# A change to a kernel

A Trainium2 kernel in Tile. Each change is traced through the code before it is run; then its result is given, and at the end why.

## The inputs

From the reference program:

~~~python
D_MODEL = 1024
BATCH = 1
SEQ = 512
DEPTH = 1
DEC_BATCH = 1
DEC_SEQ = 64
PAST_LEN = 512
CHUNK = 64
HEAD_DIM = 64
N_HEADS = D_MODEL // HEAD_DIM
RWKV_W = N_HEADS * HEAD_DIM
LORA_W = 64
LORA_A = 64
LORA_G = 128
SHIFT_W = 3 * RWKV_W + LORA_W + LORA_A + LORA_G
GMLP_W = D_MODEL
GMLP_CHUNK = 128
GMLP_GC = 128
GMLP_GROUPS = GMLP_W // GMLP_GC
IN_W = SHIFT_W + 2 * GMLP_W + 2 * D_MODEL
D_FF = -(-8 * D_MODEL // (3 * 256)) * 256
RMS_EPS = 1e-6
GN_EPS = 64e-5
LN_EPS = 1e-5
kernel_name = "rwkv7_gmlp_griffin_merge_stream_step"
_drawn_inputs = setup_inputs
def setup_inputs(seed: int = 0) -> dict:
    key = jax.random.key(seed)
    ks = jax.random.split(key, 32)
    nrm = lambda k, shape, s: jax.random.normal(k, shape, jnp.float32) * s
    L = DEPTH
    return {
        "x_prompt": nrm(ks[0], (BATCH, SEQ, D_MODEL), 1.0),
        "x_sample": nrm(ks[1], (DEC_BATCH, DEC_SEQ, D_MODEL), 1.0),
        "state_shift": nrm(ks[2], (L, DEC_BATCH, 1, SHIFT_W), 1.0),
        "state_wkv": nrm(ks[3], (L, DEC_BATCH, N_HEADS, HEAD_DIM, HEAD_DIM), 0.1),
        "g_pre_mix": 1.0 + nrm(ks[4], (L, D_MODEL), 0.05),
        "w_in": nrm(ks[5], (L, D_MODEL, IN_W), D_MODEL ** -0.5),
        "mu_shift": jax.random.uniform(ks[6], (L, SHIFT_W), jnp.float32),
        "w0": jax.random.uniform(ks[7], (L, RWKV_W), jnp.float32, -4.0, -0.5),
        "w_lora_w": nrm(ks[8], (L, LORA_W, RWKV_W), 0.5 * LORA_W ** -0.5),
        "a0": nrm(ks[9], (L, RWKV_W), 0.1),
        "w_lora_a": nrm(ks[10], (L, LORA_A, RWKV_W), 0.5 * LORA_A ** -0.5),
        "w_lora_g": nrm(ks[11], (L, LORA_G, RWKV_W), LORA_G ** -0.5),
        "k_k": 0.85 + nrm(ks[12], (L, RWKV_W), 0.05),
        "k_a": 1.0 + nrm(ks[13], (L, RWKV_W), 0.05),
        "r_k": nrm(ks[14], (L, N_HEADS, HEAD_DIM), 0.1),
        "gn_g": 1.0 + nrm(ks[15], (L, RWKV_W), 0.05),
        "gn_b": nrm(ks[16], (L, RWKV_W), 0.01),
        "ln_v_g": 1.0 + nrm(ks[17], (L, GMLP_W), 0.05),
        "ln_v_b": nrm(ks[18], (L, GMLP_W), 0.01),
        "w_spatial": nrm(ks[19], (L, GMLP_GROUPS, GMLP_CHUNK, GMLP_CHUNK), GMLP_CHUNK ** -0.5),
        "b_spatial": 1.0 + nrm(ks[20], (L, GMLP_GROUPS, GMLP_CHUNK), 0.05),
        "w_proj_a": nrm(ks[21], (L, RWKV_W, D_MODEL), RWKV_W ** -0.5),
        "w_proj_b": nrm(ks[22], (L, GMLP_W, D_MODEL), GMLP_W ** -0.5),
        "w_o": nrm(ks[23], (L, D_MODEL, D_MODEL), D_MODEL ** -0.5),
        "g_post_mix": 1.0 + nrm(ks[24], (L, D_MODEL), 0.05),
        "g_pre_ffn": 1.0 + nrm(ks[25], (L, D_MODEL), 0.05),
        "w_gate": nrm(ks[26], (L, D_MODEL, D_FF), D_MODEL ** -0.5),
        "w_up": nrm(ks[27], (L, D_MODEL, D_FF), D_MODEL ** -0.5),
        "w_down": nrm(ks[28], (L, D_FF, D_MODEL), D_FF ** -0.5),
        "g_post_ffn": 1.0 + nrm(ks[29], (L, D_MODEL), 0.05),
    }
def setup_inputs(seed=0):
    import zlib
    import numpy as np
    out = dict(_drawn_inputs(seed))
    spreads = {}
    factors = {'gn_g': 3.276, 'gn_b': 27.933, 'ln_v_b': 5.817, 'b_spatial': 2.839}
    for name, (base, spread) in spreads.items():
        noise = np.random.default_rng([zlib.crc32(name.encode()), seed]).standard_normal(out[name].shape)
        drawn = base * np.exp(spread * noise) if base else spread * noise
        out[name] = __import__('jax').numpy.asarray(drawn.astype(out[name].dtype))
    for name, factor in factors.items():
        out[name] = (out[name] * factor).astype(out[name].dtype)
    return out
~~~

## The kernel

This version passes the check below. Parts that the changes do not touch are left out, as marked.

~~~python
import numpy as np
import concourse.bass as bass
from concourse import mybir
F32 = mybir.dt.float32
F32R = mybir.dt.float32r
ACT = mybir.ActivationFunctionType
ALU = mybir.AluOpType
AX = mybir.AxisListType
PSUM = bass.MemoryType.PSUM
P = 128
D = 1024
TS = 64
TP = 512
T = TS + TP
HALF = T // 2
NH = 16
HD = 64
NPAIR = NH // 2
NCH = T // 64
# ... lines 20 to 22 left out
KD = D // P
RMS_EPS = 1e-6
GN_EPS = 64e-5
LN_EPS = 1e-5
CDEC = float(np.exp(-0.5))
WB = 3
HPO = 3000
TCKW = dict(schedule_with_timeline_sim=True)
F0 = 3
OAE = (0, 0, 0, 0, 0, 0, 0, 0)
# ... lines 33 to 42 stand in the diff
VEC = {}
_n = 0
for _name, _w in (
    ("g_pre_mix", 8), ("mu", 26), ("w0", 8), ("a0", 8), ("k_k", 8), ("k_a", 8), ("r_k", 8),
    ("gn_g", 8), ("gn_b", 8), ("g_post_mix", 8), ("g_pre_ffn", 8), ("g_post_ffn", 8), ("shift", 26), ("ln_g", 8), ("ln_b", 8),
):
    VEC[_name] = _n
    _n += _w
NVEC = _n
SB = 16
NU = 2 * (64 // SB) * 10
# ... lines 54 to 67 left out
def host_layout(a):
    a = {k: np.asarray(v) for k, v in a.items()}
    x = np.concatenate([a["x_sample"][0], a["x_prompt"][0]], 0)
    o = {"xT": x.T.reshape(KD, P, T).transpose(1, 0, 2)}
# ... lines 72 to 82 left out
    parts = [a["g_pre_mix"], a["mu_shift"], a["w0"], a["a0"], a["k_k"], a["k_a"], a["r_k"], a["gn_g"], a["gn_b"],
# ... lines 84 to 87 left out
    lo = np.stack([np.concatenate([ww, ww]), np.concatenate([wa, wa]), wg])
    o["w_lora"] = lo.reshape(3, P, NPAIR, P).transpose(2, 1, 0, 3)
    o["rows"] = np.concatenate([a["ln_v_g"], a["ln_v_b"], a["b_spatial"].reshape(1, -1)], 0)
# ... lines 91 to 94 left out
OUTS = {
    "yT": (KD, P, T),
# ... lines 97 to 99 left out
    "vn_s": (TS, D),
}
def host_outputs(o):
    y = np.asarray(o["yT"]).reshape(D, T).T
# ... lines 104 to 110 left out
class Weave:
    def __init__(self):
        self.now, self.rows = 0.0, P
        self.events = {}
        self.banks = [0.0] * 4
        self.items, self.queue, self.cur = [], [], None
    def signal(self, *ev):
        self.events[ev] = self.now
# ... lines 119 to 130 left out
    def load_next(self):
# ... lines 132 to 136 left out
        if it is not None:
            self.items.remove(it)
            self.queue.append([it, it[1](), False])
# ... lines 140 to 146 left out
    def convert(self, i=0, **kw):
        if self.queue and not self.queue[i][2]:
            it, raw, _ = self.queue[i]
            self.queue[i][1:] = it[2](raw, **kw), True
    def begin(self):
        if not self.queue:
            return None
        it, w, _ = self.queue.pop(0)
# ... lines 155 to 158 left out
    def run(self, *streams):
        waits = {s: 0.0 for s in streams}
        while waits if streams else True:
            go, first = None, None
            for s in waits:
                t = self.ready(waits[s])
                if t is not None and t <= self.now:
                    go = s
                    break
                if t is not None:
                    first = t if first is None else min(first, t)
            if go is not None:
# ... lines 171 to 176 left out
            if self.cur is None:
                self.cur = self.begin()
            if self.cur is not None:
# ... lines 180 to 185 left out
            if first is None:
                assert not streams, "no stream can go on"
                return
            self.now = first
def layer(tc, I, O):
    from contextlib import ExitStack
    nc = tc.nc
    pe, dve, act, pool, sp = nc.tensor, nc.vector, nc.scalar, nc.gpsimd, nc.sync
    f = lambda t: t.bitcast(F32)
    def mk(name, **kw):
# ... lines 196 to 202 stand in the diff
    vec = cp.tile([P, NVEC], F32, name="vec")
    ident = cst[:, C_ID:C_ID + P]
    bones = cst[:, C_ONES:C_ONES + P]
    mask = cst[:, C_MASK:C_MASK + P]
    one = cst[:, C_ONE:C_ONE + 1]
    low = cst[:, C_LOW:C_LOW + 1]
# ... lines 209 to 217 stand in the diff
    def mmul(out, lhsT, rhs, **kw):
        n = 1
        for d in rhs.shape[1:]:
            n *= d
        rows = lhsT.shape[0]
        if rows != clk.rows:
            clk.now += 0.12
            clk.rows = rows
        if rhs.dtype == F32R:
            clk.now += 0.011 + n / 2400
        elif rows == P:
            clk.now += max(n, P) / 600
        else:
            clk.now += n / 2000 if rows == 64 else 0.037 if rows == 32 else 0.02
        return pe.matmul(out, lhsT, rhs, **kw)
# ... lines 233 to 235 left out
    def wraw(src):
        raw = wp.tile([P, KD * P], F32, tag="raw", bufs=2, name="raw")
        sp.dma_start(raw[:, :src.shape[1]], src)
        return raw, src.shape[1]
    def wsplit(rawc, pin=False, own=None):
        raw, cols = rawc
        hi, lo = own or [wp.tile([P, KD * P], F32R, tag=tag, bufs=WB, name=tag) for tag in ("whi", "wlo")]
        keep = tc.keep_in_program_order if pin else lambda ins: ins
        keep(act.activation(hi[:, :cols], raw[:, :cols], ACT.Copy))
        for c0 in range(0, cols, 512):
            c1 = min(c0 + 512, cols)
            keep(pool.tensor_tensor(lo[:, c0:c1], raw[:, c0:c1], f(hi[:, c0:c1]), ALU.subtract))
        return hi, lo
    def wload(src):
        return wsplit(wraw(src))
    def wblock(wsrc, kts=KD):
        return [wload(wsrc[:, k * P:min(k + KD, kts) * P]) for k in range(0, kts, KD)]
    def ahead(todo):
        raws, done = [], {}
        def load():
            if todo:
                key, src, own = todo.pop(0)
                raws.append((key, wraw(src), own))
        def split_next(n=1):
            for _ in range(n):
                if raws:
                    key, raw, own = raws.pop(0)
                    done.setdefault(key, []).append(wsplit(raw, pin=True, own=own and own()))
                    load()
        load()
        return done, load, split_next
    def mm(outs, wb, xh, xl, k, kts, halves=(0, 1), cut=HALF):
        hi, lo = wb[k // KD]
        ws = slice((k % KD) * P, (k % KD + 1) * P)
        for n, (w, x) in enumerate(((hi, xh), (hi, xl), (lo, xh))):
            for h in halves:
                mmul(outs[h], w[:, ws], x[k][:, h * cut:(cut, T)[h]], start=k == 0 and n == 0, stop=k == kts - 1 and n == 2)
    def split(p, src, name, scale=None, eng=dve):
        hi = p.tile([P, T], F32R, tag=name + "h", bufs=1, name=name + "h")
        lo = p.tile([P, T], F32R, tag=name + "l", bufs=1, name=name + "l")
        if scale is None:
            act.activation(hi, src, ACT.Copy)
            eng.tensor_tensor(lo, src, f(hi), ALU.subtract)
        else:
            act.activation(hi, src, ACT.Copy, scale=scale)
            dve.scalar_tensor_tensor(lo, src, scale, f(hi), ALU.mult, ALU.subtract)
# ... lines 282 to 288 stand in the diff
            if more is not None:
                mmul(s[:, j:j + 1], more[:, t0:t0 + P], one, start=False, stop=True)
            clk.now += 0.1
        dve.tensor_scalar(m[:, 0:n], s[:, 0:n], 1.0 / D, RMS_EPS, ALU.mult, ALU.add)
        pool.tensor_tensor(out[:, 0:n], m[:, 0:n], mhalf[:, 0:n], ALU.pow)
    chalf = cp.tile([P, 1], F32, name="chalf")
    dve.memset(chalf, 0.5)
    mhalf = cp.tile([P, 10], F32, name="mhalf")
    dve.memset(mhalf, -0.5)
# ... lines 298 to 303 left out
    EV = [{"hp": p_} for p_ in range(NPAIR)]
    lat = lambda n, p_: LAT.get(f"{n}@{p_}", LAT[n])
    R = {}
    def until(*ev):
        while ev not in clk.events:
            yield True
    def item(need, srcs, body):
        return (need, lambda: [wraw(src) for src in srcs], lambda raws, pin=True: [wsplit(r, pin=pin) for r in raws], body)
    def project(blk, done, need=None, after=()):
        def body(ws):
            held = []
            for h in range(2):
                ps = psd("pj")[:, 0:HALF]
                for k in range(KD):
                    mm({h: ps}, ws, hh, hl, k, KD, halves=(h,))
                    yield
                held.append((h, ps))
                while h == 1 and any(ev not in clk.events for ev in after):
                    yield True
                while held and all(ev in clk.events for ev in after):
                    done(*held.pop(0))
        return item(need, [I["w_in"][blk]], body)
    def shift_block(name, base, p_):
        take = []
        def done(h, ps):
            if h == 0:
                take.append(Shifted(base + p_, name))
            EV[p_][name] = take[0](h, ps)
# ... lines 332 to 338 stand in the diff
            if h == 0:
                st.append(wp.tile([P, T], F32, tag="st", bufs=3, name="st"))
            if base != BLK_U:
                act.activation(st[0][:, HS[h]], ps, ACT.Tanh, scale=0.5)
            else:
                act.activation(st[0][:, HS[h]], ps, ACT.Copy)
            if h == 1:
                sp.dma_start(dst[j], st[0])
# ... lines 347 to 362 stand in the diff
    fillers.pop(0)
    for _ in range(F0):
        clk.items.append(spill(*fillers.pop(0)))
    for p_ in range(NPAIR):
        for nm, b in (("k", BLK_K), ("r", BLK_R), ("v", BLK_V)):
            if p_ > 0:
                clk.items.append(shift_block(nm, b, p_))
        for _ in range(FILL[p_]):
            clk.items.append(spill(*fillers.pop(0)))
    clk.items += [gv_quarter(qd) for qd in range(4)]
    clk.items += [spill(*x_, need=("chain", NPAIR - 1)) for x_ in fillers]
    class Shifted:
        def __init__(self, blk, tag, tp=None, scale=False):
            self.blk, self.tag, self.tp, self.scale = blk, tag, tp, scale
        def __call__(self, h, ps):
            blk, hs = self.blk, HS[h]
            if h == 0:
                tp = ep if self.tp is None else self.tp
# ... lines 381 to 386 left out
            e = (TS, HALF)[h]
            act.activation(shc[:, blk, h:h + 1], ps[:, e - 1:e], ACT.Copy)
            act.activation(q[:, hs.start + 1:hs.stop + 1], ps, ACT.Copy, scale=V("mu", blk))
            if h == 0:
                act.activation(q[:, 0:TS + 1:TS], first[:, blk, :], ACT.Copy)
            with tc.high_priority(HPO):
                dve.scalar_tensor_tensor(o[:, hs], ps, omm[:, blk:blk + 1], q[:, hs], ALU.mult, ALU.add)
            return o
    h_es, hp = mk("hpool", side="right")
    l_es, lp = mk("lora", side="right")
    x_es, xp = mk("xpool")
    act.dma_start(vec, I["vec"])
    x, uh, ul, wf = [], [], [], []
    for k in range(KD):
        t = xp.tile([P, T], F32, name=f"x{k}")
        sp.dma_start(t, I["xT"][:, k, :])
        x.append(t)
        if k in (0, 2, 5):
            wf.append(wblock(I["w_in"][(BLK_DW, BLK_DG, BLK_K)[len(wf)]]))
# ... lines 406 to 409 left out
    pool.tensor_scalar(omm, VS("mu", 26), -1.0, 1.0, ALU.mult, ALU.add)
    first = cp.tile([P, 26, 2], F32, name="first")
    pool.memset(first, 0.0)
    pool.tensor_tensor(first[:, :, 0], VS("mu", 26), VS("shift", 26), ALU.mult)
# ... lines 414 to 420 left out
    pool.tensor_scalar(omka, VS("k_a", 8), -0.5, 1.0, ALU.mult, ALU.add)
# ... lines 422 to 425 left out
    for rows in (slice(0, 64), slice(64, 128)):
# ... lines 427 to 444 left out
    with tc.manual_schedule(engines={mybir.EngineType.PE}):
        pk = [psd("pk")[:, 0:HALF]]
        rb = [psd("rb"), ps1("rb")]
# ... lines 448 to 454 left out
        with tc.high_priority():
            for j, (t0, n) in enumerate(GRP):
                dst = rb[0][:, 64 + t0:64 + t0 + n] if j < 3 else rb[1][:, (j - 3) * P:(j - 2) * P]
# ... lines 458 to 494 left out
    hh, hl = [], []
# ... lines 496 to 509 left out
    S = fixed("S", NCH + 1, HD)
# ... lines 511 to 516 left out
    PLACE = {c: (j, half_) for c, j, half_ in CHUNKS}
    PLACE2 = {c: (j, half_) for c, j, half_ in PLACES2 if (j, half_) != (2, 0)}
    CROSS = [(c, c // 4) for i in range(4) for c in ((i, 4 + i) if i % 2 == 0 else (4 + i, i))] + [(8, 2)]
    HR = (slice(0, 64), slice(64, 128))
    def lora_raw(hp_):
        raw = lp.tile([P, 3 * P], F32, tag="lraw", bufs=1, name="lraw")
        sp.dma_start(raw, I["w_lora"][hp_].rearrange("p a b -> p (a b)"))
        return raw
    def lora_w(raw, pin=True):
        parts = []
        keep = tc.keep_in_program_order if pin else lambda ins: ins
        for tag, c0, c1, n in (("lw", 0, 256, 2), ("lg", 256, 384, 3)):
            hi = lp.tile([P, c1 - c0], F32R, tag=tag + "h", bufs=n, name=tag + "h")
            lo = lp.tile([P, c1 - c0], F32R, tag=tag + "l", bufs=n, name=tag + "l")
            keep(act.activation(hi, raw[:, c0:c1], ACT.Copy))
            keep(pool.tensor_tensor(lo, raw[:, c0:c1], f(hi), ALU.subtract))
            parts.append((hi, lo))
        return parts
    def elementwise(E):
        hp_ = E["hp"]
        if hp_ == 0:
            yield LAT["z0"]
# ... lines 539 to 542 left out
        for dst, w0, xx, b0 in ((sgf, 0, dwr, 0), (ta, 128, dar, 8)):
            for hs in HS:
                yield from clk.free()
                z = ps1("z", 1.0)
                mmul(z[:, 0:HALF], lh[:, w0:w0 + 128], xx[:, hs], start=True, stop=False)
                mmul(z[:, 0:HALF], ll[:, w0:w0 + 128], xx[:, hs], start=False, stop=True)
                act.activation(dst[:, hs], z[:, 0:HALF], ACT.Tanh, scale=0.5, bias=half[:, b0 + hp_:b0 + hp_ + 1])
                yield LAT["z"]
        act.activation(sgf, sgf, ACT.Identity, scale=0.5, bias=chalf)
        L = ep.tile([P, NCH, 64], F32, tag="L", name="L")
        dve.tensor_tensor_scan(L.rearrange("p c t -> p (c t)"), rmask.rearrange("p c t -> p (c t)"), sgf, 0.0,
                               ALU.mult, ALU.add)
# ... lines 555 to 563 left out
        act.activation(q2, k, ACT.Square, scale=V("k_k", hp_))
        aq = ep.tile([P, T], F32, tag="aq", name="aq")
        act.activation(aq, ta, ACT.Identity, scale=nkk[:, hp_:hp_ + 1], bias=nkk[:, hp_:hp_ + 1])
        act.activation(ta, ta, ACT.Identity, scale=hka[:, hp_:hp_ + 1], bias=omka[:, hp_:hp_ + 1])
        pool.tensor_tensor(aq, aq, k, ALU.mult)
        if hp_ + 1 < NPAIR:
            lraw = lora_raw(hp_ + 1)
        yield (("k", hp_), lat("n2", hp_))
        yield from clk.free()
        s = ps1("n2", 1.6)[:, 0:10].rearrange("p (j h) -> p j h", h=2)
# ... lines 574 to 579 stand in the diff
        rmul = ep.tile([P, 5, 2, P], F32, tag="rmul", name="rmul")
        pool.tensor_tensor(rmul.rearrange("p j h t -> p (j h) t"), mask.unsqueeze(1).broadcast_to([P, 10, P]), rn.unsqueeze(2).broadcast_to([P, 10, P]), ALU.mult)
        km = ta
        pool.tensor_tensor(km, ta, k, ALU.mult)
        aq3 = aq.rearrange("p (c t) -> p c t", t=64)
        km3 = km.rearrange("p (c t) -> p c t", t=64)
        yield (("r", hp_), 0.0)
# ... lines 587 to 595 left out
        dve.scalar_tensor_tensor(by_chunk(AR[:, 0, :]), k3, V("k_k", hp_), EL[:, :, 0:64], ALU.mult, ALU.mult)
        dve.tensor_tensor(by_chunk(BK[:, 0, :]), aq3, EN, ALU.mult)
        dve.tensor_tensor(by_chunk(BK[:, 1, :]), km3, EN, ALU.mult)
        dve.tensor_tensor(by_chunk(AR[:, 1, :]), r3, EL[:, :, 1:65], ALU.mult)
        yield lat("am0", hp_)
        AB = rp.tile([P, 5, 2, 192], F32, tag="AB", bufs=2, name="AB")
        AK = rp.tile([P, 5, 2, P], F32, tag="AK", bufs=2, name="AK")
# ... lines 603 to 609 stand in the diff
            for h, rows in enumerate(HR):
                inner(pm[h][:, j], HR[half_], rows, 0, c)
        pn = banks()
        for c, j, half_ in PLACES2[8:]:
            for x in range(2):
                for h, rows in enumerate(HR):
                    inner(pn[h][:, x], HR[half_], rows, x, c)
# ... lines 617 to 627 left out
        yield LAT["am"]
        yield from clk.free(2)
        pm = banks()
        for c, j, half_ in PLACES[:8]:
            for h, rows in enumerate(HR):
                inner(pm[h][:, j], HR[half_], rows, 1, c)
# ... lines 634 to 637 left out
        for x in range(2):
            pool.tensor_tensor(by_chunk(BK[:, x, :]), by_chunk(BK[:, x, :]), EL[:, :, 64:65].broadcast_to([P, NCH, 64]), ALU.mult)
        E.update(AR=AR, AK=AK, BK=BK, rn=rn, eC=eC)
        clk.signal("A", hp_)
        if hp_ + 1 < NPAIR:
            lora[hp_ + 1] = lora_w(lraw)
        if hp_ > 1:
            yield (("oa", hp_ - 2), 0.0)
# ... lines 646 to 649 left out
        act.activation(rkh, rk, ACT.Copy)
        pool.tensor_tensor(rkl, rk, f(rkh), ALU.subtract)
        bonus = rp2.tile([P, T], F32, tag="bonus", bufs=2, name="bonus")
        yield LAT["bo0"]
        yield (("v", hp_), LAT["v"])
        v = E["v"]
        for hs in HS:
            yield from clk.free()
            sb = ps1("bo", 2.0)
            mmul(sb[:, 0:HALF], bonesr, rkh[:, hs], start=True, stop=False)
            mmul(sb[:, 0:HALF], bonesr, rkl[:, hs], start=False, stop=True)
            dve.tensor_tensor(bonus[:, hs], sb[:, 0:HALF], v[:, hs], ALU.mult)
            yield LAT["bo"]
        E["bonus"] = bonus
        clk.signal("elem", hp_)
    def turns(E):
        hp_, AB, AR, AK, BK, rn, eC = (E[n] for n in ("hp", "AB", "AR", "AK", "BK", "rn", "eC"))
        by_chunk = lambda t: t.rearrange("p (c t) -> p c t", t=64)
        if hp_ > 0:
            yield (("wide", hp_ - 1), 0.0)
        yield lat("tb0", hp_)
# ... lines 671 to 674 left out
        rest = ps1("tr", 5.0).rearrange("p (j v) -> p j v", v=P)
        for i, (dst, src) in enumerate(((At, AR[:, 0, :]), (Kt, BK[:, 1, :]), (AB, BK[:, 0, :]))):
            yield from clk.free()
            pt = ps1("tb", 1.5).rearrange("p (j v) -> p j v", v=P)
            for j in range(5):
                t0 = (START, START2)[i == 2][j]
# ... lines 681 to 713 left out
    def inverse(E):
        hp_, AB, di = E["hp"], E["AB"], d_inv[E["hp"]]
        M = rp.tile([P, SB, SB], F32, tag="M", name="M")[0:NU]
        sp.dma_start(M.rearrange("u s t -> u (s t)"), di[0].rearrange("h b u s t -> (h b u) (s t)"))
        X = rp.tile([P, SB, SB], F32, tag="X", name="X")[0:NU]
# ... lines 719 to 737 left out
        U = AB.rearrange("p j h t -> p (j h) t")
# ... lines 739 to 749 left out
        act.activation(PT, pp, ACT.Copy, scale=low)
# ... lines 751 to 766 left out
        for _, a1 in blocks:
# ... lines 768 to 774 left out
        for _, a1 in blocks:
            act.activation(IT[a1:a1 + 32, :, 0:32], pp[a1:a1 + 32], ACT.Copy)
        clk.signal("it", hp_)
    def batch(E):
        hp_ = E["hp"]
# ... lines 780 to 782 left out
        AB = E["AB"]
# ... lines 784 to 789 left out
        for b, rows, j0, j1 in ((0, slice(0, P), 0, 2), (1, slice(0, P), 2, 4), (2, HR[1], 4, 5)):
# ... lines 791 to 816 left out
        for ps, cs in parts:
# ... lines 818 to 827 left out
        py = [ps1("y", 3.2).rearrange("p (u v) -> p u v", v=HD) for _ in range(3)]
        order = [x for c, _ in CROSS for x in ([(c, *PLACE2[c])] + ([(3, 2, 0)] if c == 3 else []))]
        for n in range(2):
            begun = set()
            for c, j2, half2 in order:
                b, (j, half_) = j2 // 2, PLACE[c]
                rows = HR[half_]
# ... lines 835 to 842 left out
    def chain(E):
        AR, C, S0, hp_ = (E[n] for n in ("AR", "C", "S0", "hp"))
        add = lambda c: C[:, PLACE[c][1], PLACE[c][0], :]
        state = lambda c: S0 if c == 0 else add(1) if c == 2 else S[:, c, :]
        for n, cs in enumerate([(2, 0)] + [(c,) for c in range(3, NCH)]):
            pc = ps1c("pc").rearrange("p (i v) -> p i v", v=HD)
            for i, c in enumerate(cs):
                mmul(pc[:, i], TD[:, c, :], state(c), start=True, stop=True)
            for i, c in enumerate(cs):
                last = c in (0, NCH - 1)
                dst = rp.tile([P, HD], F32, tag="So", bufs=2, name="So") if last else S[:, c + 1, :]
# ... lines 854 to 860 left out
        py = [ps1("py", 2.2)[:, 0:320].rearrange("p (j v) -> p j v", v=HD) for _ in range(2)]
# ... lines 862 to 867 left out
    def finish(E):
        hp_, y = E["hp"], E["Y"]
# ... lines 870 to 886 left out
        for js, t0, t1 in (((0, 2, 1, 3), 0, START2[4]), ((4,), START2[4], T)):
# ... lines 888 to 895 left out
        for hs in HS:
            yield from clk.free()
            ps = ps1("g", 1.4)
            for n, (w, xx) in enumerate(((lh, dgh), (lh, dgl), (ll, dgh))):
                mmul(ps[:, 0:HALF], w, xx[:, hs], start=n == 0, stop=n == 2)
            dve.tensor_tensor(o[:, hs], o[:, hs], ps[:, 0:HALF], ALU.mult)
            yield 0.0
        sp.dma_start(d_oa[hp_], o)
        clk.signal("oa", hp_)
    def slot(i, dt=F32):
        return R["gp"].tile([P, D], dt, tag=f"s{i}", bufs=1, name=f"s{i}")
    def elem_all():
        for p_ in range(NPAIR):
            if p_ > 0:
                yield (("elem", p_ - 1), 0.0)
            yield from elementwise(EV[p_])
        sp.dma_start(O["shift"], shc)
        yield (("values", NPAIR - 1), 0.0)
        e_es.close()
        R["g"], R["gp"] = mk("gmlp")
        R["vn"] = [slot(j) for j in range(5)]
        clk.signal("vn")
        R["ln"] = [slot(5 + i) for i in range(2)]
        R["tril"] = R["gp"].tile([P, P], F32, name="tril")
        sp.dma_start(R["tril"], I["cst"][:, NCST:])
        for i in range(2):
            sp.dma_start(R["ln"][i][0:64], I["rows"][i:i + 1, :].broadcast_to([64, D]))
    def inv_all():
        for p_ in range(NPAIR):
            yield (("A", p_), 0.0)
            yield from inverse(EV[p_])
    def turn_all():
        for p_ in range(NPAIR):
            yield (("A", p_), 0.0)
            yield from turns(EV[p_])
    def batch_all():
        for p_ in range(NPAIR):
            yield from batch(EV[p_])
    def chain_all():
        for p_ in range(NPAIR):
            yield (("inv", p_), LAT["ch0"])
            yield from chain(EV[p_])
    def fin_all():
        for p_ in range(NPAIR):
            yield (("chain", p_), 0.0)
            yield from finish(EV[p_])
    oas, obs, ms, fs, ds = ([], []), ([], []), ([], []), ([], []), ([], [])
    def keepers(xs, pair):
        xs[0].append(pair[0])
        xs[1].append(pair[1])
    def mixed(name, **kw):
        return R["mp"].tile([P, T], F32, tag=name, name=name, **{"bufs": 1, **kw})
    def oa_all():
        yield (("chain", NPAIR - 1), 0.0)
        r_es.close()
        R["m"], R["mp"] = mk("merge")
        raw = []
        wide = lambda n: R["mp"].tile([P, D], F32, tag=n, bufs=1, name=n)
        def load(j):
            raw.append(wide(("bias", "wsT")[j - 2])[:, 0:T] if j in (2, 3) else mixed(("gin", "", "zb", "xt")[j // 2], bufs=2))
            sp.dma_start(raw[j], d_oa[j])
        def cut(j):
            keepers(oas, split(R["mp"], raw[j], f"m{j}", eng=(dve, pool)[OAE[j]]))
# ... lines 959 to 964 stand in the diff
                R["bias"], R["wsT"] = wide("bias"), wide("wsT")
                sp.dma_start(R["bias"], I["rows"][2:3, :].broadcast_to([P, D]))
                sp.dma_start(R["wsT"].rearrange("p (g t) -> p g t", t=P), I["wsT"])
            yield LAT["oaj"]
        clk.signal("mp")
        yield (("oa", NPAIR - 1), 0.0)
        load(NPAIR - 1)
        yield LAT["oa"]
        cut(NPAIR - 1)
        yield (("behind",), 0.0)
        r2_es.close()
        l_es.close()
        h_es.close()
        R["d0"], R["dp0"] = mk("hidden0", side="right")
        R["x"], R["xf"] = mk("xf", side="right")
        R["f"], R["fp"] = mk("ffnin", side="right")
        R["m2"], R["map"] = mk("merge2")
        clk.signal("xf")
    def ln_all():
        yield (("gv", 3), LAT["ln"])
        gp, (gain, shift) = R["gp"], R["ln"]
        for vn, (_, n) in zip(R["vn"], GRP):
            st = gp.tile([P, 2, 6], F32, tag="bst", bufs=2, name="bst")
            for i in range(2):
                dve.bn_stats(st[0:n, i, :], vn[0:n, i * 512:(i + 1) * 512])
            mv = gp.tile([P, 2], F32, tag="bmv", bufs=2, name="bmv")
            dve.bn_aggr(mv[0:n], st[0:n])
            rs = gp.tile([P, 1], F32, tag="brs", bufs=2, name="brs")
            dve.tensor_scalar(rs[0:n], mv[0:n, 1:2], LN_EPS, None, ALU.add)
            pool.tensor_tensor(rs[0:n], rs[0:n], mhalf[0:n, 0:1], ALU.pow)
            mr = gp.tile([P, 1], F32, tag="bmr", bufs=2, name="bmr")
            dve.scalar_tensor_tensor(mr[0:n], mv[0:n, 0:1], -1.0, rs[0:n], ALU.mult, ALU.mult)
            act.activation(vn[0:n], vn[0:n], ACT.Identity, scale=rs[0:n, 0:1], bias=mr[0:n, 0:1])
            if n == 64:
                for i in range(2):
                    cs = slice(i * 512, (i + 1) * 512)
                    pool.tensor_tensor(vn[0:n, cs], vn[0:n, cs], gain[0:n, cs], ALU.mult)
                    dve.tensor_tensor(vn[0:n, cs], vn[0:n, cs], shift[0:n, cs], ALU.add)
                sp.dma_start(O["vn_s"], vn[0:64])
            yield 0.0
        clk.signal("ln")
    def half_sum(j):
        return R["map"].tile([P, T], F32, tag=f"y{j}", bufs=1, name=f"y{j}")
    def gate_in(src, tag="gin"):
        t = mixed(tag, bufs=2)
        sp.dma_start(t, src)
        return t
    def ob_all():
        yield (("ln",), 0.0)
        yield (("mp",), 0.0)
        wsT3 = R["wsT"].rearrange("p (g t) -> p g t", t=P)
        pool.tensor_tensor(wsT3, wsT3, R["tril"].unsqueeze(1).broadcast_to([P, 8, P]), ALU.mult)
# ... lines 1017 to 1030 stand in the diff
                mmul(pz[1][:, c * P:(c + 1) * P], R["vn"][1 + c][:, gs], wsT3[:, g, :], start=True, stop=True)
            zb = mixed("zb", bufs=2)
            bs = R["bias"][:, gs]
            dve.tensor_tensor(zb[:, 0:64], pz[0][:, 0:64], bs[:, 0:64], ALU.add)
            dve.scalar_tensor_tensor(zb[:, 64:T].rearrange("p (c t) -> p c t", t=P), pz[1].rearrange("p (c t) -> p c t", t=P), V("ln_g", g),
                                     pb[:, gs].unsqueeze(1).broadcast_to([P, 4, P]), ALU.mult, ALU.add)
            ut = gate_in(d_u[g], "xt")
            pool.tensor_tensor(zb, zb, ut, ALU.mult)
            keepers(obs, split(R["xf"], zb, f"x{g}"))
            yield LAT["zz"]
# ... lines 1041 to 1045 left out
    todo = [(("w_proj_a", j), I["w_proj_a"][j], None) for j in range(8)]
    for j in range(8):
        todo.append((("w_proj_b", j), I["w_proj_b"][j], None))
        if j - 1 in EARLY:
            i = EARLY[j - 1]
            todo.append((("w_o", i), I["w_o"][i], own(i - 5)))
    todo += [(("w_o", j), I["w_o"][j], None) for j in range(5)]
# ... lines 1053 to 1061 stand in the diff
            if step is not None and k % KD == 0:
                step()
            mm(ps, wb, xs[0], xs[1], k, kts)
# ... lines 1065 to 1071 stand in the diff
            if step is not None and k % KD == 0:
                step()
            mm({h: dst}, wb, xs[0], xs[1], k, kts, halves=(h,), cut=cut)
            yield
        return dst
    def normed_product(ev, ws, name, step, xs, kts, nlast, evac, cut=HALF):
        wb = lambda j: ws.setdefault((name, j), [])
        for j in range(8 - nlast):
            ps = yield from whole("po", wb(j), xs, kts, lambda: step(j, 0))
            for h in range(2):
                evac(j, ps[h], HS[h])
        for h in range(2):
            for j in range(8 - nlast, 8):
                ps = yield from half_product("po", wb(j), xs, kts, h, lambda: step(j, h), cut=cut)
                evac(j, ps, (slice(0, cut), slice(cut, T))[h])
            clk.signal(ev, h)
    STARTS = ((0, 128, 160), (288, 416, 448))
    CUT = 320
    ENDS = ((0, 128, 192), (320, 448))
    def square_sum(q, acc, src, first, hs, eng=dve):
        if first:
            act.activation(acc[:, hs], src, ACT.Square)
        else:
            q = q()
            act.activation(q[:, hs], src, ACT.Square)
            eng.tensor_tensor(acc[:, hs], acc[:, hs], q[:, hs], ALU.add)
    def rstd_row(p, acc, starts, tag, more=None):
        m = p.tile([P, 3], F32, tag=tag + "m", bufs=2, name="rm")
# ... lines 1100 to 1106 stand in the diff
        return b[:, 0:starts[-1] + P - starts[0]]
    mix_q = lambda: mixed("zb", bufs=2)
    y, xt = [], []
    last_sq = rmask.rearrange("p c t -> p (c t)")
    def evac1(j, ps, hs):
        if j == 7:
            act.activation(last_sq[:, hs], ps, ACT.Square)
        act.activation(y[j][:, hs], ps, ACT.Copy, scale=V("g_post_mix", j))
        if j < 7:
            square_sum(mix_q, R["acc1"], ps, j == 0, hs)
    fcount = [0, 0]
    def norm1(h):
        hs = HS[h]
        yield (("po", h), LAT["rs"])
        b = yield from rstd_row(R["fp"], R["acc1"], STARTS[h], "r1", last_sq)
        keep = tc.keep_in_program_order
        fh, fl = fs
        for j in range(10):
            if j < 8:
                keep(dve.tensor_tensor(y[j][:, hs], y[j][:, hs], b, ALU.mult))
            if 1 <= j < 9:
                i = j - 1
                keep(dve.tensor_tensor(y[i][:, hs], y[i][:, hs], xt[i][:, hs], ALU.add))
                act.activation(fh[i][:, hs], y[i][:, hs], ACT.Copy, scale=V("g_pre_ffn", i))
            if j > 1:
                i = j - 2
                keep(dve.scalar_tensor_tensor(fl[i][:, hs], y[i][:, hs], V("g_pre_ffn", i), f(fh[i][:, hs]), ALU.mult, ALU.subtract))
                fcount[h] = i + 1
# ... lines 1135 to 1166 stand in the diff
        rs2 = R["rs2"]
        dh, dl = ds
        g = R["fp"].tile([P, T], F32, tag="fg", bufs=1, name="fg")
        for h, (pg, _) in pgu.items():
            keep(dve.tensor_tensor(g[:, HS[h]], pg, rs2[:, HS[h]], ALU.mult))
        t = R["fp"].tile([P, T], F32, tag="ft", bufs=1, name="ft")
        act.activation(t[:, ts], g[:, ts], ACT.Tanh, scale=0.5)
        keep(dve.scalar_tensor_tensor(t[:, ts], t[:, ts], 1.0, g[:, ts], ALU.add, ALU.mult))
        pool.tensor_tensor(t[:, ts], t[:, ts], rs2[:, ts], ALU.mult)
        for h, (_, pu) in pgu.items():
            dve.tensor_tensor(t[:, HS[h]], t[:, HS[h]], pu, ALU.mult)
        act.activation(dh[j][:, ts], t[:, ts], ACT.Copy, scale=0.5)
        dve.scalar_tensor_tensor(dl[j][:, ts], t[:, ts], 0.5, f(dh[j][:, ts]), ALU.mult, ALU.subtract)
    halfway = {}
    def hidden():
        yield (("y", 1), 0.0)
        for h in range(2):
            for j in range(NF):
                yield (("fp", h, j), 0.0)
                yield (("rs2", h), 0.0)
                swiglu(j, {h: halfway[h, j]}, HS[h], pin=True)
                clk.signal("d", h, j)
        for j in range(8):
            sp.dma_start(d_x1[j], y[j])
        R["m2"].close()
        R["m"].close()
        R["g"].close()
        R["d"], dp = mk("hidden")
        for j in range(NF, NFF):
            for x, n in zip(ds, "hl"):
                x.append(dp.tile([P, T], F32R, name=f"d{j}{n}"))
        clk.signal("hidden")
    out_q = lambda: R["op"].tile([P, T], F32, tag="nsq", bufs=1, name="nsq")
    def evac3(j, ps, hs):
        if j < 7:
            act.activation(R["y2"][j][:, hs], ps, ACT.Copy, scale=V("g_post_ffn", j))
            square_sum(out_q, R["acc3"], ps, j == 0, hs)
        else:
            act.activation(R["sq7"][:, hs], ps, ACT.Square)
            act.activation(R["y2"][j][:, hs], ps, ACT.Copy, scale=V("g_post_ffn", j))
    def norm3(h):
        hs = (slice(0, CUT), slice(CUT, T))[h]
        yield (("pd", h), LAT["rs"])
        y2, x1 = R["yw"][:, :, hs], R["xw"][:, :, hs]
        b = yield from rstd_row(R["op"], R["acc3"], ENDS[h], "r3", R["sq7"])
        keep = tc.keep_in_program_order
        for j0, j1, eng in ((0, 2, pool), (2, 4, pool), (4, 6, dve), (6, 8, dve)):
            js = slice(j0, j1)
            keep(dve.tensor_tensor(y2[:, js], y2[:, js], b.unsqueeze(1).broadcast_to([P, j1 - j0, hs.stop - hs.start]), ALU.mult))
# ... lines 1216 to 1227 stand in the diff
                dve.scalar_tensor_tensor(o[:, HS[h]], t[:, HS[h]], 1.0, ps[h], ALU.add, ALU.mult)
            y.append(o)
        yield from until("mp")
        early = []
        for j in range(3):
            split_next(j < 2)
            early.append((yield from whole("pa", ws["w_proj_a", j], oas, KD, ks=range(KD - 1))))
        for j in range(3):
            t = gate_in(d_ga[j])
            yield from whole("pa", ws["w_proj_a", j], oas, KD, ps=early[j], ks=(KD - 1,))
            split_next(j == 0)
            yield from until("xf")
            pa_done(j, t, early[j])
        clk.signal("early")
        for j in range(3, 8):
            t = gate_in(d_ga[j])
            split_next()
            pa_done(j, t, (yield from whole("pa", ws["w_proj_a", j], oas, KD)))
        ma = list(y)
        for j in range(8):
            t = gate_in(d_gb[j])
            split_next(1 + (j in EARLY))
            ps = yield from whole("pb", ws["w_proj_b", j], obs, KD)
            for h in range(2):
                dve.scalar_tensor_tensor(t[:, HS[h]], t[:, HS[h]], 1.0, ps[h], ALU.add, ALU.mult)
# ... lines 1253 to 1259 stand in the diff
                xt.append(wp.tile([P, T], F32, tag="st", bufs=3, name="xt"))
            elif j < 5:
                xt.append(R["mp"].tile([P, D], F32, tag=("bias", "wsT")[j - 3], bufs=1, name="xt"))
            elif j < 7:
                xt.append(mixed("xt", bufs=2))
            else:
                xt.append(R["fp"].tile([P, T], F32, name="xt"))
            sp.dma_start(xt[j][:, 0:T], I["xT"][:, j, :])
        for j in range(8):
            keepers(fs, [R["xf"].tile([P, T], F32R, tag=f"x{j}{n}", bufs=1, name=f"f{j}{n}") for n in "hl"])
        yield from normed_product("po", ws, "w_o", lambda j, h: split_next(STEPS.get((j, h), 0)), ms, KD, NLAST, evac1)
        for j in range(NF):
            for x, n in zip(ds, "hl"):
                x.append(R["dp0"].tile([P, T], F32R, name=f"d{j}{n}"))
        for h, js in ((0, (0, 1)), (1, (0,)), (1, (1,))):
# ... lines 1275 to 1281 stand in the diff
                for j in js:
                    for n, ps in zip(("w_gate", "w_up"), halfway[h, j]):
                        mm({h: ps}, ws[n, j], fs[0], fs[1], k, KD, halves=(h,))
                        yield
            for j in js:
                if h == 1:
                    split_next(2)
                clk.signal("fp", h, j)
        for j in range(NF, NFF):
            pgu = []
            for n in ("w_gate", "w_up"):
                if (j, n) == (NF, "w_gate"):
                    yield from until("d", 0, 1)
                if (j, n) == (NF, "w_up"):
                    yield from until("hidden")
                split_next()
                pgu.append((yield from whole("fg", ws[n, j], fs, KD)))
            swiglu(j, dict(enumerate(zip(*pgu))), slice(0, T))
        R["f"].close()
        R["x"].close()
        R["o"], op = mk("outp", side="right")
# ... lines 1303 to 1309 left out
        yield from normed_product("pd", ws, "w_down", lambda j, h: split_next(1 - h), ds, NFF, 2, evac3, CUT)
    def behind_split(started):
        ws, load, split_next = started
        split_next()
        load()
        return ws, split_next
    clk.items.append((("chain", NPAIR - 1), lambda: ahead(todo), behind_split, lambda started: behind(*started)))
    with tc.manual_schedule(engines={mybir.EngineType.PE}):
        lora = {0: lora_w(lora_raw(0), pin=False)}
        for nm, b in (("k", BLK_K), ("r", BLK_R), ("v", BLK_V)):
            take = Shifted(b, nm, scale=True)
            EV[0][nm] = [take(h, raw0[nm][:, HS[h]]) for h in range(2)][1]
            clk.signal(nm, 0)
        clk.run(chain_all(), fin_all(), batch_all(), inv_all(), turn_all(), elem_all(), norm1(0), norm1(1), norm2(0), norm2(1), hidden(), oa_all(), ob_all(),
                ln_all(), norm3(0), norm3(1))
    R["o"].close()
    R["d0"].close()
    R["d"].close()
    w_es.close()
    c_es.close()
    ps_es.close()
# ... lines 1331 to 1336 left out
    I = {k[3:]: nc.dram_tensor(k, v.shape, mybir.dt.from_np(v.dtype), kind="ExternalInput").ap() for k, v in arrays.items()}
# ... lines 1338 to 1342 left out
~~~

## The check

Each version is built for the chip and then run in the instruction-level simulator with its race detector on. The run must end, and the outputs must be finite and agree with the reference within bounds. A version can fail by a data race, a semaphore race, a deadlock, NaN or inf, wrong values, a read of memory that it has not written, or a refusal by the build. The simulator fills memory that was never written with NaN and refuses most reads of bytes that still belong to an earlier tile. Tile gives a tile its slot at its first write; tiles of one tag take their slots in the order in which the code first writes them, while other ready work may be reordered; a deadlock over slots is found when the kernel is built.

## Change 1, to the kernel above

~~~diff
--- before.py
+++ after.py
@@ -33,10 +33,10 @@
 FILL = (2, 2, 2, 2, 2, 2, 2, 6)
 LAT = {
     "z0": 5.4, "z": 0.85, "n2": 8.2, "n2t": 0.4, "am0": 3.7, "am": 2.0, "tb0": 3.5, "tb": 1.3, "tv0": 5.2, "tv": 2.2, "bo0": 3.5, "v": 2.2, "bo": 0.4,
-    "last": 0.4, "ln": 3.5, "oa": 3.9, "oaj": 1.2, "z1": 15.0, "zs": 3.0, "zz": 1.5, "rs": 2.15, "rb": 2.8, "f": 1.1, "f0": 1.0, "sq": 0.44,
-    "M": 9.0, "X": 0.75, "U": 11.0, "m1": 2.3, "m2": 2.4, "mp": 4.2, "mu": 2.0, "d0": 2.2, "e0": 3.1, "y0": 3.5,
-    "ch0": 3.4, "S": 1.6, "y": 0.5, "gn1": 4.0, "gn2": 6.0, "to": 3.5, "to1": 0.45, "g": 1.8,
-    "am0@0": 6.4, "am0@1": 5.6, "n2@0": 10.5, "n2@1": 8.2, "tb0@1": 3.5, "M@0": 7.0,
+    "last": 0.4, "ln": 3.5, "oa": 3.9, "oag": 1.0, "oaj": 1.6, "z1": 15.0, "zs": 3.0, "zz": 1.5, "rs": 2.15, "rb": 2.8, "f": 1.1, "f0": 1.0, "sq": 0.44,
+    "M": 9.0, "X": 0.75, "U": 12.0, "m1": 2.3, "m2": 2.4, "mp": 4.2, "mu": 2.0, "d0": 2.2, "e0": 3.1, "y0": 3.5,
+    "ch0": 8.0, "S": 1.8, "y": 0.5, "gn1": 4.0, "gn2": 6.0, "to": 3.5, "to1": 0.45, "g": 1.8,
+    "am0@0": 6.4, "am0@1": 5.6, "n2@0": 14.0, "n2@1": 8.2, "tb0@1": 3.5, "M@0": 7.0,
 }
 BLK_R, BLK_K, BLK_V, BLK_DW, BLK_DG = 0, 8, 16, 24, 25
 BLK_U, BLK_GV, BLK_GA, BLK_GB = 26, 34, 42, 50
@@ -196,7 +196,6 @@
         es = ExitStack()
         return es, es.enter_context(tc.tile_pool(name=name, bufs=1, **kw))
     ps_es, psum = mk("ps", space=PSUM)
-    nb = {"a": 4}
     c_es, cp = mk("const")
     w_es, wp = mk("weights")
     cst = cp.tile([P, C_X0], F32, name="cst")
@@ -209,9 +208,15 @@
     V = lambda n, j=0: vec[:, VEC[n] + j:VEC[n] + j + 1]
     VS = lambda n, k: vec[:, VEC[n]:VEC[n] + k]
     psd = lambda name: psum.tile([P, 512], F32, tag="d", bufs=3, name=name)
+    small, wide_ = [], []
     def ps1(name, hold=0.0):
         clk.take(hold)
-        return psum.tile([P, 512], F32, tag="a", bufs=nb["a"], name=name)
+        small.append(("a0", "a1")[len(small) % 2])
+        return psum.tile([P, 512], F32, tag=small[-1], bufs=2, name=name)
+    def psh(name, rows=P):
+        wide_.append(((("a1", 2),) * 2 + (("pc", 1),) + (("d", 3),) * 3)[len(wide_) % 6])
+        return psum.tile([P, 512], F32, tag=wide_[-1][0], bufs=wide_[-1][1], name=name)
+    norm_bank = lambda name: psum.tile([P, 512], F32, tag="a0", bufs=2, name=name)
     ps1c = lambda name: psum.tile([P, 512], F32, tag="pc", bufs=1, name=name)
     HS = (slice(0, HALF), slice(HALF, T))
     clk = Weave()
@@ -282,7 +287,7 @@
         return hi, lo
     GRP = [(0, 64)] + [(64 + 128 * n, 128) for n in range(4)]
     def rstd_cols(out, m, sq, starts, s=None, more=None):
-        s = ps1("rs") if s is None else s
+        s = norm_bank("rs") if s is None else s
         n = len(starts)
         for j, t0 in enumerate(starts):
             mmul(s[:, j:j + 1], sq[:, t0:t0 + P], one, start=True, stop=more is None)
@@ -332,7 +337,7 @@
             if h == 1:
                 clk.signal(name, p_)
         after = [("elem", p_ - 1)] + [("values", p_ - 1)] * (name == "v") if p_ > 0 else []
-        return project(base + p_, done, need=("A", p_ - 1) if p_ > 0 else None, after=after)
+        return project(base + p_, done, need=("n", p_ - 1) if p_ > 0 else None, after=after)
     def spill(base, j, dst, need=None):
         st = []
         def done(h, ps):
@@ -347,16 +352,21 @@
         return project(base + j, done, need)
     def gv_quarter(qd):
         def body(ws):
-            for j, (t0, n) in enumerate(GRP):
-                dst = psd("gv")[0:n, 0:256]
-                for k in range(KD):
-                    hi, lo = ws[k // 4]
-                    wsl = slice((k % 4) * 256, (k % 4) * 256 + 256)
-                    for i, (xx, w) in enumerate(((hh, hi), (hl, hi), (hh, lo))):
-                        mmul(dst, xx[k][:, t0:t0 + n], w[:, wsl], start=k == 0 and i == 0, stop=k == KD - 1 and i == 2)
-                    yield
-                yield from until("vn")
-                act.activation(R["vn"][j][0:n, qd * 256:(qd + 1) * 256], dst, ACT.Copy)
+            dst = {}
+            for k0, js in ((None, (0,)), (None, (1,)), (0, (2, 3, 4)), (4, (2, 3, 4))):
+                for j in js:
+                    t0, n = GRP[j]
+                    if j not in dst:
+                        dst[j] = psd("gv")[0:n, 0:256]
+                    for k in range(KD) if k0 is None else range(k0, k0 + 4):
+                        hi, lo = ws[k // 4]
+                        wsl = slice((k % 4) * 256, (k % 4) * 256 + 256)
+                        for i, (xx, w) in enumerate(((hh, hi), (hl, hi), (hh, lo))):
+                            mmul(dst[j], xx[k][:, t0:t0 + n], w[:, wsl], start=k == 0 and i == 0, stop=k == KD - 1 and i == 2)
+                        yield
+                    if k0 != 0:
+                        yield from until("vn")
+                        act.activation(R["vn"][j][0:n, qd * 256:(qd + 1) * 256], dst[j], ACT.Copy)
             clk.signal("gv", qd)
         return item(("A", NPAIR - 1), [I["w_gv"][qd, i] for i in range(2)], body)
     fillers = [(b, j, dst) for b, dst in ((BLK_GA, d_ga), (BLK_GB, d_gb), (BLK_U, d_u)) for j in range(8)]
@@ -574,6 +584,7 @@
         for j in range(5):
             mmul(s[:, j, :], q2[:, START2[j]:START2[j] + P], bones[:, 0:P:64], start=True, stop=True)
         clk.now += LAT["n2t"]
+        clk.signal("n", hp_)
         rn = rp.tile([P, 10], F32, tag="rn", bufs=2, name="rn")
         dve.tensor_scalar(rn, s.rearrange("p j h -> p (j h)"), 1e-24, None, ALU.max)
         dve.reciprocal(rn, rn)
@@ -603,7 +614,7 @@
         E["AB"] = AB
         maskb = mask.unsqueeze(1).broadcast_to([P, 4, P])
         inner = lambda pm, rows_, rows, x, c: mmul(pm[rows_].rearrange("p (a t) -> p a t", t=64), BK[rows, x, c * 64:(c + 1) * 64], AR[rows, :, c * 64:(c + 1) * 64], start=True, stop=True)
-        banks = lambda: [ps1("am", 3.6).rearrange("p (j t) -> p j t", t=P) for _ in range(2)]
+        banks = lambda: [ps1("am", 4.4).rearrange("p (j t) -> p j t", t=P) for _ in range(2)]
         yield from clk.free(4)
         pm = banks()
         for c, j, half_ in PLACES2[:8]:
@@ -959,6 +970,7 @@
         for j in range(NPAIR - 1):
             load(j)
         yield LAT["oa"]
+        yield (("gv", 2), LAT["oag"])
         for j in range(NPAIR - 1):
             cut(j)
             if j == 3:
@@ -1017,14 +1029,14 @@
         yield (("early",), LAT["z1"])
         pb = R["ln"][0]
         for i in range(2):
-            ps = psum.tile([P, 512], F32, tag="h", bufs=6, name="zs")
+            ps = psh("zs")
             mmul(ps, one.broadcast_to([P, P]), R["wsT"][:, i * 512:(i + 1) * 512], start=True, stop=True)
             for g in range(4 * i, 4 * i + 4):
                 gs = slice(g * P, (g + 1) * P)
                 dve.scalar_tensor_tensor(pb[:, gs], ps[:, (g % 4) * P:(g % 4 + 1) * P], V("ln_b", g), R["bias"][:, gs], ALU.mult, ALU.add)
         yield LAT["zs"]
         for g in range(8):
-            pz = [psum.tile([P, 512], F32, tag="h", bufs=6, name="z") for _ in range(2)]
+            pz = [psh("z") for _ in range(2)]
             gs = slice(g * P, (g + 1) * P)
             mmul(pz[0][:, 0:64], R["vn"][0][0:64, gs], wsT3[0:64, g, 0:64], start=True, stop=True)
             for c in range(4):
@@ -1053,9 +1065,8 @@
     todo += [((n, j), I[n][j], own(0) if (j, n) == (NF - 1, "w_up") else None) for j in range(NFF) for n in ("w_gate", "w_up")]
     last_w = lambda k0: lambda: [R["op"].tile([P, min(KD, NFF - k0) * P], F32R, name=f"w{k0}{n}") for n in "hl"]
     todo += [(("w_down", j), I["w_down"][j][:, k0 * P:min(k0 + KD, NFF) * P], last_w(k0) if j == 6 else None) for j in range(8) for k0 in range(0, NFF, KD)]
-    psh = lambda name: psum.tile([P, 512], F32, tag="h", bufs=6, name=name)[:, 0:HALF]
     def whole(name, wb, xs, kts, step=None, ps=None, ks=None):
-        ps = [psh(name) for _ in range(2)] if ps is None else ps
+        ps = [psh(name)[:, 0:HALF] for _ in range(2)] if ps is None else ps
         for k in range(kts) if ks is None else ks:
             while len(xs[0]) <= k:
                 yield True
@@ -1065,7 +1076,7 @@
             yield
         return ps
     def half_product(name, wb, xs, kts, h, step=None, ready=lambda k: True, cut=HALF):
-        dst = psum.tile([P, 512], F32, tag="h", bufs=6, name=name)[:, 0:(cut, T - cut)[h]]
+        dst = psh(name)[:, 0:(cut, T - cut)[h]]
         for k in range(kts):
             while not ready(k):
                 yield True
@@ -1100,7 +1111,7 @@
         r = p.tile([P, 3], F32, tag=tag + "r", bufs=2, name="rr")
         rstd_cols(r, m, acc, starts, more=more)
         yield LAT["rb"]
-        b = ps1("rb")
+        b = norm_bank("rb")
         for j, t0 in enumerate(starts):
             t0 -= starts[0]
             mmul(b[:, t0:t0 + P], r[:, j:j + 1].broadcast_to([P, P]), ident, start=True, stop=True)
@@ -1135,32 +1146,14 @@
             yield LAT["f0"] if j == 0 else LAT["f"]
         clk.signal("y", h)
     def norm2(h):
-        hs, starts = HS[h], STARTS[h]
+        hs = HS[h]
         yield (("y", h), 0.0)
-        if h == 1:
-            yield (("rs2", 0), 0.0)
-        else:
-            R["s2"] = ps1("s2")
-        s2 = R["s2"]
-        sums = s2[:, HALF:HALF + len(starts)]
-        qs = []
-        for j in range(9):
-            if j < 8:
-                q = mixed("zb", bufs=2)
-                act.activation(q[:, hs], y[j][:, hs], ACT.Square)
-                qs.append(q)
+        for j in range(8):
+            square_sum(mix_q, R["acc2"], y[j][:, hs], j == 0, hs, (dve, pool)[h])
             yield LAT["sq"]
-            if j > 0:
-                for i, t0 in enumerate(starts):
-                    mmul(sums[:, i:i + 1], qs[j - 1][:, t0:t0 + P], one, start=(i, j) == (0, 1), stop=j == 8, skip_group_check=True)
-        m, r = [R["fp"].tile([P, 3], F32, tag="r2" + n, bufs=2, name="r2" + n) for n in "mr"]
-        dve.tensor_scalar(m, sums, 1.0 / D, RMS_EPS, ALU.mult, ALU.add)
-        pool.tensor_tensor(r, m, mhalf[:, 0:3], ALU.pow)
-        yield LAT["rb"]
-        for j, t0 in enumerate(starts):
-            t0 -= starts[0]
-            mmul(s2[:, t0:t0 + P], r[:, j:j + 1].broadcast_to([P, P]), ident, start=True, stop=True)
-        act.activation(R["rs2"][:, hs], s2[:, 0:HALF], ACT.Copy)
+        yield LAT["rs"]
+        b = yield from rstd_row(R["fp"], R["acc2"], STARTS[h], "r2")
+        act.activation(R["rs2"][:, hs], b, ACT.Copy)
         clk.signal("rs2", h)
     def swiglu(j, pgu, ts, pin=False):
         keep = tc.keep_in_program_order if pin else lambda ins: ins
@@ -1216,12 +1209,7 @@
             keep(eng.tensor_tensor(y2[:, js], y2[:, js], x1[:, js], ALU.add))
             sp.dma_start(O["yT"][js, :, hs].rearrange("j p t -> p j t"), y2[:, js])
     def behind(ws, split_next):
-        nonlocal ps_es, psum
         clk.signal("behind")
-        ps_es.close()
-        ps_es, psum = mk("ps2", space=PSUM)
-        nb["a"] = 2
-        ps1("rs")
         def pa_done(j, t, ps):
             o = half_sum(j)
             for h in range(2):
@@ -1253,7 +1241,7 @@
             dve.tensor_tensor(ma[j], ma[j], t, ALU.add)
             keepers(ms, split(R["mp"], ma[j], f"m{j}", scale=0.5))
         y[:] = [half_sum(j) for j in range(8)]
-        R["acc1"] = mixed("gin", bufs=2)
+        R["acc1"], R["acc2"] = [mixed("gin", bufs=2) for _ in range(2)]
         R["rs2"] = R["fp"].tile([P, T], F32, name="rs2")
         for j in range(8):
             if j < 3:
@@ -1275,7 +1263,7 @@
             if (h, js) == (1, (1,)):
                 yield from until("d", 0, 0)
             for j in js:
-                halfway[h, j] = [psum.tile([P, 512], F32, tag="h", bufs=6, name="fp")[:, 0:HALF] for _ in range(2)]
+                halfway[h, j] = [psh("fp")[:, 0:HALF] for _ in range(2)]
             for k in range(KD):
                 while fcount[h] <= k:
                     yield True
~~~

### Trace

1. Inventory, in diff order.
- `LAT`: `oag` is added; `oaj`, `U`, `ch0`, `S`, `n2@0` are larger. Only the modelled clock changes.
- `nb` is removed.
- `ps1` alternates tags `a0`/`a1`. `psh` walks a fixed six-entry list of tags: `a1,a1,pc,d,d,d`. `norm_bank` uses `a0`.
- `rstd_cols` and `rstd_row` use `norm_bank`.
- `shift_block` needs `("n", p_-1)` instead of `("A", p_-1)`. `"n"` is signalled after the `n2` matmuls.
- `gv_quarter` is reordered, with three accumulators open at once.
- The `am` hold becomes 4.4.
- `oa_all` also waits for `("gv", 2)`.
- The `zs`, `z`, `whole`, `half_product` and `halfway` tiles come from `psh`.
- `norm2` uses `square_sum` into `acc2`, then `rstd_row`.
- `behind` no longer closes and reopens the PSUM pool.
- `acc2` is a second `gin` tile.

2. PSUM capacity. `d` 3 + `a0` 2 + `a1` 2 + `pc` 1 = 8 banks of 2 KiB, which is exactly PSUM. Every user of a tag names the same bufs. The space closes.

3. `need=("n", p_-1)`: can the item for pair p block v of pair p-1? The k, r and v items of p-1 stand earlier in `clk.items`, and their need `("n", p-2)` is met earlier. Evacuation is still gated by `after`, `("elem", p_-1)`. At most two `d` banks are held in `held`. No cycle shows, though the body of `load_next` is left out.

4. `gv_quarter`. j=0 and j=1 run all eight k and are copied out. Then j=2,3,4 run k 0..3 and afterwards k 4..7. `start` is only at k=0 and `stop` only at k=7, each `dst[j]` in its own bank, so no `first_mm` disturbs another group (the Trainium skill's PSUM page gives that bank-wide clearing). Three open tiles fit `bufs=3`, because the copies of 0 and 1 are already emitted. The condition `k0 != 0` copies for None and 4 only. Each row group is written once per quarter. Correct.

5. `norm2`. At j=0 `acc2[:, hs]` is written by ACT; j=1..7 add q. Pool adds for h=1 have all operands in SBUF, so they are legal. `STARTS` covers 0..288 and 288..576. `b` has 288 columns, matching `rs2[:, hs]`. `acc1` and `acc2` take the two `gin` slots after the last `gate_in(d_gb[j])`. `hidden` waits for `rs2` of both halves before `R["m"].close()`. This closes.

6. `norm_bank`, two slots. norm1(0) and norm1(1) can each hold a `b`. norm2(0) begins only after `("y", 0)`, when norm1(0)'s reads are emitted. norm2(1) waits for `("y", 1)`. Never a third holder; it closes.

7. finish(7) still calls `ps1` (tile `g`), which can choose `a1`, while early[0] holds both `a1` until `oas[7]` exists. That would be a cycle if a `g` tile came after `early` began. `behind` follows gv quarter 3. A quarter costs 40 x 3 x (0.011 + 256/2400), about 14 us, and `mp` lies at least 3.9 + 7 x 1.6 after the chain. Part of finish's body is left out, so this is possible but not established.

8. `halfway`. Eight tiles are taken as pairs n, n+1, n+2, n+3; the fourth falls on the tags of the first, which `until("d", 0, 0)` has released. The later `until("d", 0, 1)` and `until("hidden")` match pairs n+1 and n+2. It closes.

9. `psh` with two interleaved users: `behind` runs `whole("pa", ...)` while `ob_all` takes `zs` and `z` tiles. Pairs cycle with period three: A=(a1,a1), B=(pc,d), C=(d,d). With the old tag `h` of six slots, a z tile could take any free slot. Now it must wait for its named tag. Can a z pair land on the tags of a `whole` that is still accumulating?

10. Pace. One k of `whole` is six F32R matmuls of 288 columns: 6 x (0.011 + 0.12) = 0.786 us, and 8 k make 6.3 us. A z group costs about 1.1 us of PE, then `yield LAT["zz"]` = 1.5. So a z group comes after every second k (1.57 > 1.5), up to four per `whole`. The third one after the `whole` took its pair lands on the same letter.

11. By hand. early is A,B,C. After `clk.signal("early")`: pa3 = A (0..6.3), pa4 = B (..12.6), pa5 = C. `z1` = 15.0 comes due during pa5's k=3. `zs` takes pair A; `LAT["zs"]` = 3.0 is four more k, the end of pa5. g0 = B. pa6 = C; g1 = A after two k, g2 = B after four, g3 = C after six. pa6 holds two of three `d`, so g3 can squeeze through the third slot, since pz[0] is drained by a DVE add before pz[1] needs it. g4 = A. pa7 = B, holding `pc` and one `d`; g5 = C, g6 = A, g7 = B after six k. g7's pz[0] wants `pc`, the only slot, held by pa7.

12. Is pa7's `pc` released otherwise? Its reader is `dve.scalar_tensor_tensor(o..., ps[h], ...)` in `pa_done`, which needs pa7's k=7 matmuls. Those are emitted after g7, and `with tc.manual_schedule(engines={mybir.EngineType.PE})` keeps PE in that order. g7's matmul waits for the slot, the slot waits for k=7, and k=7 stands behind g7. This is a cycle.

13. Is it only a phase accident? If g0 slips to one k inside pa6, then pa6 = B, g0 = C, g1 = A, g2 = B, and `pc` is wanted inside pa6: the same cycle. A `whole` on A is stuck likewise, since both `a1` are held. Only a `whole` on C escapes, and two successive products carrying z groups cannot both be C with four groups between them (shift of five pairs). The lines of `run` that turn a yield into a time are left out, so the phase is modelled, not read.

14. Weighing: data values, PSUM flags and operand legality all hold. The riskiest change is the fixed tag rotation under two interleaved streams. The forecast is a slot deadlock found at the build, with the possible `g` tile clash of step 7 of the same kind.

Verdict before the run: it deadlocks (chance of passing: 23 in 100).

### Result

The version deadlocked.

~~~text
DeadlockException: Deadlock detected!
Tile xt_10327 (needed by I-10328, InstDMACopy from kernel.py::1255) is waiting for a slot of tag 'bias' of pool 'merge' (bufs=1); all of that tag's slots are held by bias_8925.
Tile xt_10329 (needed by I-10330, InstDMACopy from kernel.py::1255) is waiting for a slot of tag 'wsT' of pool 'merge' (bufs=1); all of that tag's slots are held by wsT_8926.
Tile gin_9827 (needed by I-9828, InstDMACopy from kernel.py::1022) is waiting for a slot of tag 'gin' (without tag= or offset=, a tile's tag is its name) of pool 'merge' (bufs=2); all of that tag's slots are held by gin_9648, gin_9761.
Tile z_9729 (needed by I-9731, InstMatmult from kernel.py::237) is waiting for a slot of tag 'pc' of pool 'ps' (bufs=1); all of that tag's slots are held by pa_9657.
Tile raw_9768 (needed by I-9769, InstDMACopy from kernel.py::243) is waiting for a slot of tag 'raw' (without tag= or offset=, a tile's tag is its name) of pool 'weights' (bufs=2); all of that tag's slots are held by raw_9525, raw_9655.
Tile xt_10333 (needed by I-10334, InstDMACopy from kernel.py::1255) is waiting for a slot of tag 'xt' (without tag= or offset=, a tile's tag is its name) of pool 'merge' (bufs=2); all of that tag's slots are held by xt_10331, xt_9739.
If the tiles on a line above must be live at the same time, raise bufs= for their tag or give some of them another tag.
  line 1327, in kernel: with tile.TileContext(nc, **TCKW) as tc:
~~~

## Trying a fix

Step 12 found it: `z_9729` wants the one `pc` bank, which `pa_9657` holds while still accumulating. `ob_all` needs banks outside the products' rotation. `norm_bank` has two `a0` slots, idle between `finish` and `norm1`, and `zs` shares the slip.

~~~diff
--- before.py
+++ after.py
@@ -1030,5 +1030,5 @@
         pb = R["ln"][0]
         for i in range(2):
-            ps = psh("zs")
+            ps = norm_bank("zs")
             mmul(ps, one.broadcast_to([P, P]), R["wsT"][:, i * 512:(i + 1) * 512], start=True, stop=True)
             for g in range(4 * i, 4 * i + 4):
@@ -1037,5 +1037,5 @@
         yield LAT["zs"]
         for g in range(8):
-            pz = [psh("z") for _ in range(2)]
+            pz = [norm_bank("z") for _ in range(2)]
             gs = slice(g * P, (g + 1) * P)
             mmul(pz[0][:, 0:64], R["vn"][0][0:64, gs], wsT3[0:64, g, 0:64], start=True, stop=True)
~~~

A `z` tile now waits only for DVE reads of an earlier `zs` or `z`, never for an unfinished product. The 18 tiles taken out of `psh` are three whole rotations, so later phases stay. PSUM stays at eight banks. `norm1` needs `obs` complete, so it cannot interleave. The risk is a later fault which this deadlock hid, in `norm2`, the half products or `halfway`; their recounted slots close. Chance of passing: 85 in 100.

The patched version passed the check.

The run confirms the patch; it was not run on a chip. It cures the fault: no `zs` or `z` tile shares a tag with an open product. It gives up overlap: one z pair fills `a0`, so the next waits for its DVE reads. "waits only for DVE reads of an earlier `zs` or `z`" is too narrow: `ps1` also uses `a0`, so the first may wait for its readers.

## Why change 1 failed

The rule comes from the code and the message: one in-order queue cannot wait for a slot whose release depends on a later instruction of that same queue. Under `manual_schedule` the order of PE is fixed as emitted. Before the change, tag `"h"` had `bufs=6`: one product and one z pair need four, and any free slot serves.

On a chip. The build stops while the instructions are being ordered, so no program exists and nothing reaches a chip.

The trace in hindsight. The forecast was right. Steps 9 to 12 decided it: period three, z groups about every second k, a group on the open product's tags, and the PE order.

That the z group is g7 follows from the `xt` line: its holders are `xt_9739` and `xt_10331`, the latter a tile of `behind`'s own `xt` loop, so no later z group took an `xt` slot. That the product is pa7 is likely, not named. The phase in steps 10, 11 and 13 was modelled over left-out `run` lines. The clash of a `g` tile in step 7 is not reported; the patched version still gives early `pa` tiles and `ps1` the tag `a1`, and passes.

To carry over. When a shared pool of PSUM slots is replaced by a fixed tag rotation, and two streams interleave on one in-order engine, count how many takes by the short-lived user fit inside one long-held tile, and check whether the rotation returns to its tag while no slot of that tag can come free before the long-held tile is finished.
